# A change to a kernel

A Trainium2 kernel in Tile. Each change is traced through the code before it is run; then its result is given, and at the end why.

## The inputs

From the reference program:

~~~python
D_MODEL = 1024
BATCH = 1
SEQ = 2048
DEPTH = 1
DEC_BATCH = 8
DEC_SEQ = 1
PAST_LEN = 16384
PAGE_SIZE = 128
D_MIX = D_MODEL
C_CONV = D_MIX // 2
CONV_WIDTH = 31
DN_HEADS = 4
DN_DK = (D_MIX - C_CONV) // DN_HEADS
DN_DV = DN_DK
DN_QK = DN_HEADS * DN_DK
DN_V = DN_HEADS * DN_DV
QKV_COLS = 2 * DN_QK + DN_V
SHORT_CONV = 4
DN_CHUNK = 64
N_MEM = 256
MEM_HEADS = 4
MEM_HD = D_MODEL // MEM_HEADS
D_FF = -(-8 * D_MODEL // (3 * 256)) * 256
O_GLU_A = 0
O_GLU_B = C_CONV
O_QKV = 2 * C_CONV
O_Z = O_QKV + QKV_COLS
O_BETA = O_Z + DN_V
O_DECAY = O_BETA + DN_HEADS
IN_COLS = O_DECAY + DN_HEADS
kernel_name = 'hymba_conformer_gdn_memxattn_step'
~~~

The reference program's inputs, by name, type and shape:

~~~text
x_prompt: float32 [1, 2048, 1024]
x_sample: float32 [8, 1, 1024]
mem_prompt: float32 [1, 256, 1024]
cache_conv: float32 [1, 8, 30, 512]
state_short_conv: float32 [1, 8, 3, 1536]
state_delta: float32 [1, 8, 4, 128, 128]
cache_mem_k: float32 [1, 8, 256, 4, 256]
cache_mem_v: float32 [1, 8, 256, 4, 256]
norm_mix: float32 [1, 1024]
w_in: float32 [1, 1024, 3080]
conv_w: float32 [1, 31, 512]
conv_b: float32 [1, 512]
conv_ln_g: float32 [1, 512]
conv_ln_b: float32 [1, 512]
sc_w: float32 [1, 4, 1536]
a_log: float32 [1, 4]
dt_bias: float32 [1, 4]
dn_norm: float32 [1, 128]
w_out: float32 [1, 1024, 1024]
norm_mem_q: float32 [1, 1024]
norm_mem_kv: float32 [1, 1024]
w_mq: float32 [1, 1024, 1024]
w_mk: float32 [1, 1024, 1024]
w_mv: float32 [1, 1024, 1024]
w_mo: float32 [1, 1024, 1024]
norm_ffn: float32 [1, 1024]
w_gate: float32 [1, 1024, 2816]
w_up: float32 [1, 1024, 2816]
w_down: float32 [1, 2816, 1024]
norm_f: float32 [1024]
~~~

## The kernel

This version passes the check below. Parts that the changes do not touch are left out, as marked.

~~~python
from contextlib import ExitStack
import concourse.bass as bass
import concourse.tile as tile
from concourse import mybir
from concourse.masks import make_identity
from concourse._compat import with_exitstack
F32 = mybir.dt.float32
F32R = mybir.dt.float32r
AF = mybir.ActivationFunctionType
ALU = mybir.AluOpType
AX = mybir.AxisListType
P = 128
# ... lines 13 to 15 left out
TB = 512
# ... lines 17 to 26 left out
MH = 4
MD = 256
DFF = 2816
NF = DFF // P
# ... lines 31 to 33 left out
HALO = 32
SLACK = 2000.0
VEC = (
    ("norm_mix", KC), ("norm_mem_q", KC), ("norm_mem_kv", KC), ("norm_ffn", KC), ("conv_b", 4), ("conv_ln_g", 4),
    ("conv_ln_b", 4), ("dn_norm", 1), ("norm_f", KC),
)
PAIRS = [(b, b + 1) for b in range(0, NB, 2)]
NG = NF // 2
NW = 6
NT2 = 28
NACT = 22
DEC_A = 1
DEC_Q = (0, 13)
DEC_O = (1, 12)
# ... lines 48 to 53 stand in the diff
NPA = 5
DSL = 1000.0
NSL = 300.0
NRAW = 11
class Clock:
    def __init__(self):
        self.at = {"pe": 0.0, "act": 0.0, "dve": 0.0, "pool": 0.0, "sp": 0.0, "dma": 0.0}
        self.ready, self.used = {}, {}
        self.table = None
        self.ring, self.nbank = {}, {"mm": 3, "s": 3, "o": 1, "cv": 1}
        self.held = set()
    def when(self, aps):
        return max([self.ready.get(a.name, 0.0) for a in aps], default=0.0)
    def bank_free(self, tag):
        names, n = self.ring.get(tag, []), self.nbank[tag]
# ... lines 69 to 71 left out
        return self.used[last] + 60 if last in self.used and last not in self.held else float("inf")
    def run(self, eng, ns, ins, out, lat=70.0):
        t = max(self.at[eng], self.when(ins), self.ready.get("free " + out.name, 0.0))
        self.at[eng] = t + ns
        for a in ins:
            self.used[a.name] = max(self.used.get(a.name, 0.0), t + ns)
        self.ready[out.name] = max(self.ready.get(out.name, 0.0), t + ns + lat)
# ... lines 79 to 85 left out
class Engine:
    def __init__(self, real, name, clock):
        self.real, self.name, self.clock = real, name, clock
    def __getattr__(self, op):
        f = getattr(self.real, op)
        def call(**kw):
# ... lines 92 to 94 left out
            src = kw.get("in_", kw.get("in0"))
            n = max(elems(out), elems(src)) if src is not None else elems(out)
            if self.name == "act":
                ns = 80 + 0.86 * n + 93 * (len(ins) - 1) + (60 if kw.get("accum_out") is not None else 0)
                t = SETS.get(kw.get("func"))
# ... lines 100 to 102 left out
            elif self.name == "dve":
                fast = op in ("tensor_copy", "tensor_scalar") and src.space != bass.MemoryType.PSUM
                ptr = any(hasattr(kw.get(k), "shape") for k in ("scalar", "scalar1"))
                ns = (125 if ptr else 65) + n * (6.2 if op == "reciprocal" else 0.53 if fast else 1.05)
            else:
                ns = 300 + n * 165 if kw.get("op") == ALU.pow else 120 + n * (2.2 if op == "tensor_tensor" else 3.4)
            self.clock.run(self.name, ns, ins, out)
            if kw.get("accum_out") is not None:
                self.clock.ready[kw["accum_out"].name] = self.clock.ready[out.name]
            return r
        return call
class Sched:
# ... lines 115 to 121 left out
    def vt(self):
        return self.clock.at["pe"]
    def add(self, gen, slack=-20.0, first=False):
        lane = [gen, self.vt, gen.__name__, slack]
        self.lanes.insert(0 if first else len(self.lanes), lane)
        return lane
    def due(self, w, slack):
        if isinstance(w, tuple):
            kind, n = w
            if kind == "dve":
                return self.clock.at["dve"] <= self.vt + n
            if kind == "ps":
                return self.clock.bank_free(n) <= self.vt + 20
            return self.room[kind]() >= n
        if isinstance(w, list):
            return self.clock.when(w) + slack <= self.vt
        if callable(w):
            return w()
        return w <= self.vt
    def tick(self):
# ... lines 142 to 144 left out
        for lane in list(self.lanes):
            while lane[0] is not None and self.due(lane[1], lane[3]):
                try:
                    w = next(lane[0])
                    if isinstance(w, (int, float)):
                        w = self.vt + max(w, 1.0)
                    elif not (isinstance(w, (tuple, list)) or callable(w)):
# ... lines 152 to 159 left out
    def wait(self, until):
        while self.vt < until:
# ... lines 162 to 164 left out
            if self.vt < until:
                d = min(100.0, until - self.vt)
                self.clock.at["pe"] += d
    def until(self, cond, why):
        t0 = self.vt
        while not cond():
            assert not self.busy
            self.hook()
            self.tick()
            if not cond():
                self.clock.at["pe"] += 50.0
                if self.vt > t0 + 2e6:
                    raise RuntimeError(why)
    def finish(self, *lanes):
        for lane in lanes:
            self.until(lambda: lane[0] is None, "finish " + lane[2])
# ... lines 181 to 186 left out
def hybrid_step(ctx: ExitStack, tc: tile.TileContext, i: dict, o: list):
    nc = tc.nc
    C = Clock()
    V, A, G = Engine(nc.vector, "dve", C), Engine(nc.scalar, "act", C), Engine(nc.gpsimd, "pool", C)
    GS = nc.gpsimd
    S = Sched(C)
    def dma(out, in_, after=0.0):
        nc.sync.dma_start(out=out, in_=in_)
        n = 4
        for x in out.shape:
            n *= x
        C.at["sp"] = max(C.at["sp"] + 60, C.when([in_]), after)
        C.at["dma"] = max(C.at["dma"], C.at["sp"] + 1100) + max(n / 360.0, 60.0)
        C.ready[out.name] = max(C.ready.get(out.name, 0.0), C.at["dma"] + 1650)
        C.used[in_.name] = max(C.used.get(in_.name, 0.0), C.at["dma"])
    def mm(out, lhsT, rhs, start, stop, skip=False):
        n = elems(rhs)
        four = lhsT.dtype == F32 or n < 256
        S.wait(max(C.when([lhsT, rhs]), C.ready.get("free " + out.name, 0.0) if start else 0.0))
        nc.tensor.matmul(out, lhsT, rhs, start=start, stop=stop, skip_group_check=skip)
        C.run("pe", 3 + max(n, 64) * (4 if four else 1) / 2.4, [lhsT, rhs], out, 90.0)
    def transpose(out, in_, identity):
        S.wait(max(C.when([in_]), C.ready.get("free " + out.name, 0.0)))
        nc.tensor.transpose(out, in_, identity)
        C.run("pe", 110.0, [in_], out, 90.0)
    cst = ctx.enter_context(tc.tile_pool(name="cst", bufs=1))
    sm = ctx.enter_context(tc.tile_pool(name="sm", bufs=2))
    wpool = ctx.enter_context(tc.tile_pool(name="wpool", bufs=NW))
    rpool = ctx.enter_context(tc.tile_pool(name="rpool", bufs=NRAW))
# ... lines 216 to 219 left out
    dram = ctx.enter_context(tc.tile_pool(name="dram", bufs=1, space=bass.MemoryType.DRAM))
    W2 = 520
    uid = [0]
    def nm(s):
        uid[0] += 1
        return f"{s}_{uid[0]}"
    live = {"t2": set(), "act": set()}
    S.room = {"t2": lambda: NT2 - len(live["t2"]), "act": lambda: NACT - len(live["act"])}
    def t2(name, shape=(P, TB), dt=F32):
        n = 1
        for x in shape[1:]:
            n *= x
        t = t2pool.tile([P, W2], dt, tag="t2", name=nm(name))
        live["t2"].add(t.name)
        assert len(live["t2"]) <= NT2, sorted(live["t2"])
        v = t[: shape[0], :n]
        if len(shape) == 3:
            v = v.rearrange("p (a b) -> p a b", a=shape[1])
        return v
# ... lines 239 to 243 left out
    def drop(*tiles):
        for t in tiles:
            kind = "t2" if t.name in live["t2"] else "act"
            live[kind].remove(t.name)
    def need(kind, n):
        S.until(lambda: S.room[kind]() >= n, "need " + kind)
    def ps(name, tag="s", shape=(P, TB)):
# ... lines 251 to 253 left out
        t = psum.tile([P, 512], F32, tag=tag, name=nm(name), bufs=C.nbank[tag])
        v = t[: shape[0], :n]
        at = C.bank_free(tag)
        C.ready["free " + v.name] = 0.0 if at == float("inf") else at
        C.ring.setdefault(tag, []).append(v.name)
        if len(shape) == 3:
            v = v.rearrange("p (a b) -> p a b", a=shape[1])
        elif len(shape) == 4:
            v = v.rearrange("p (a b c) -> p a b c", a=shape[1], b=shape[2])
        return v
    def small(name, shape, tag=None, bufs=None, dt=F32):
        return sm.tile(list(shape), dt, tag=tag or name, name=nm(name), bufs=bufs)
    def const(name, shape, dt=F32):
        return cst.tile(list(shape), dt, tag=name, name=name)
# ... lines 268 to 270 left out
    x_first = [t2("xf") for _ in range(KC)]
# ... lines 272 to 275 left out
    for name, n_ in VEC:
        vcol_at[name] = rows
        rows += n_
    vcol_t = const("vcol", [P, rows])
    load_first((0,))
    dma(vcol_t, i["vec"])
    ones = const("ones", [P, P])
    GS.memset(ones, 1.0)
    ident = const("ident", [P, P])
    make_identity(nc, ident)
    ex = const("ex", [P, 13])
    GS.memset(ex[:, 0:4], 0.5)
    GS.memset(ex[:, 4:8], -1.0)
    GS.memset(ex[:, 8:13], -0.5)
    nhalf = ex[:, 8:12]
    def vcol(name, k):
        return vcol_t[:, vcol_at[name] + k : vcol_at[name] + k + 1]
    def vcols(name, n):
# ... lines 294 to 312 stand in the diff
    plan = Plan()
    def cols(w, c0):
        for half in range(2):
            plan.append((w, "c", c0, half))
    def rows_(w, r0s, c0, wd=TB):
        for r in r0s:
            plan.append((w, "r", r, c0))
    CAT = [4, 5, 6, 7, 0, 1, 2, 3]
    STEPS = ("h0", "h1", "h2", "z0", "h3", "z1", "g0", "g1", "z2", "g2", "g3", "z3")
    for pair in PAIRS:
        for st in STEPS:
            k = int(st[1])
            if st[0] == "h":
                at = [O_QKV // P + g + k for g in (H, 0, 2 * H)]
                if k == 0:
                    for half in range(2):
                        plan.extend(("w_in", "c", c0, half) for c0 in at)
# ... lines 330 to 332 left out
            elif st[0] == "z":
# ... lines 334 to 346 left out
    def square_plan(w, order, dec):
        if dec:
            for half in range(2):
                for m in range(2):
                    plan.append((w, "q", m, tuple(order[4 * half : 4 * half + 4])))
        else:
            rows_(w, order, 0)
        for m in range(2 if dec else 4, KC):
            for half in range(2):
                plan.append((w, "q", m, tuple(order[4 * half : 4 * half + 4])))
    def ffn_steps(b):
        steps = [("Q1", 0)]
        hold = HOLD if b == NB - 2 else 0
        for f in range(NF):
            if f and not early:
                steps.append(("Q1", f))
            g = NG - 2 if f == NF - 1 else f // 2 - 1 if f % 2 == 0 and 0 < f < NF - 2 else None
            if g is not None and g >= NG - hold:
                g = None
            dec = [w for w, (db, f0) in (("w_mq", DEC_Q), ("w_mo", DEC_O)) if db == b and f0 <= f < f0 + KC]
            steps += [("P5", f), ("P6", f)]
            steps += [("dec", dec[0], 2 * (f - (DEC_Q if dec[0] == "w_mq" else DEC_O)[1]) + n) for n in range(2) if dec]
            steps += [("Q2", f), ("Q3", f), ("Q7", f)]
            early = g is None and f + 1 < NF
            if early:
                steps.append(("Q1", f + 1))
            if g is not None:
                steps.append(("down", g, 0))
            steps.append(("P4", f))
            if g is not None:
                steps += [("down", g, j) for j in range(1, KC // 2)]
        if not hold and b != NB - 1:
            steps += [("down", NG - 1, j) for j in range(KC // 2)]
        return steps
    PROD = {"P5": 0, "P6": 1, "Q3": 2, "Q7": 3}
    def ffn_key(st, f):
        if st in PROD:
            return ("sums", "c", f, PROD[st])
# ... lines 385 to 412 stand in the diff
        for hp in range(2):
            rows_("wk", range(KC), hp * TB)
        square_plan("vp", list(range(KC)), False)
    out_plan(0)
    att_plan(0)
    out_plan(1)
    for b in range(NB):
        ffn_plan(b)
        if b + 1 < NB:
            att_plan(b + 1)
        if b + 2 < NB:
            out_plan(b + 2)
        elif b + 1 < NB:
            plan.extend(("w_down", "d", g, j) for g in range(NG - HOLD, NG) for j in range(KC // 2))
    plan.extend(("w_down", "d", NG - 1, j) for j in range(KC // 2))
    wsrc = dict(i)
# ... lines 429 to 505 stand in the diff
            self.pump()
# ... lines 507 to 513 stand in the diff
                self.split()
# ... lines 515 to 520 stand in the diff
    ws = WS()
    S.hook = ws.pump
    def tick():
        ws.pump()
        S.tick()
    def get_cols(w, c0):
        return [ws.get(w, "c", c0, half) for half in range(2)]
    def wk(wt, part, kc):
        return wt[kc // 4][:, part, (kc % 4) * P : (kc % 4 + 1) * P]
    def split_ps(src, dst_hi, dst_lo, scale=None):
        if scale is None:
            A.activation(out=dst_hi, in_=src, func=AF.Copy)
            V.tensor_tensor(out=dst_lo, in0=src, in1=dst_hi.bitcast(F32), op=ALU.subtract)
        else:
            A.activation(out=dst_hi, in_=src, func=AF.Copy, scale=scale)
            V.scalar_tensor_tensor(out=dst_lo, in0=src, scalar=scale, in1=dst_hi.bitcast(F32), op0=ALU.mult, op1=ALU.subtract)
# ... lines 537 to 542 left out
    def pm(name, shape=(P, TB), more=()):
        tags = ["mm", *more]
        if not any(c[0] is not None for c in convs):
            tags.append("cv")
        if not any(c[0] is not None for c in chains):
            tags.append("o")
        free_at = lambda: min(C.bank_free(t) for t in tags)
        if free_at() == float("inf"):
            S.until(lambda: free_at() < float("inf"), "bank")
        free = {t: max(C.bank_free(t), S.vt) for t in tags}
        return ps(name, min(tags, key=lambda t: free[t]), shape)
    def gemm_cols(name, wt, src, dec=False, ks=range(KC), free=2, first=0):
        spans = spans_of(dec) if dec else [(0, TB)]
        more = ["s"] if dec and ("late" not in src or "rsb" in src) else []
        pts = [pm(name, (P, hi - lo), more) for lo, hi in spans]
        for n_, k in enumerate(ks):
            if k not in src:
                S.until(lambda: k in src, "operand " + name)
            three(pts, wk(wt, 0, first + n_), wk(wt, 1, first + n_), src[k], spans, n_ == 0, n_ == len(ks) - 1)
# ... lines 562 to 564 left out
    def three(pts, wh, wl, x, spans, first, last, skip=False):
        for w_, part in ((wh, 0), (wh, 1), (wl, 0)):
            for pt, (lo, hi) in zip(pts, spans):
                mm(pt, w_, x[:, part, lo:hi], first and w_ is wh and part == 0, last and w_ is wl, skip)
    def square(x, n=TB):
        j = t2("sqj")[:, :n]
        A.activation(out=j, in_=x, func=AF.Square, scale=1.0 / 32.0)
        return j
    def rstd(sqs, n):
# ... lines 574 to 577 left out
        for t in range(nt):
            for k, s_ in enumerate(sqs):
# ... lines 580 to 584 left out
        G.tensor_tensor(out=r, in0=m, in1=ex[:, 8 : 8 + nt], op=ALU.pow)
        yield r
        return r
    def spread(r, n, both=False, spare=RES):
# ... lines 589 to 598 left out
        A.activation(out=rb_, in_=pb, func=AF.Copy)
# ... lines 600 to 603 left out
    def norm_raw(xs, gain, res, keep, split=True, rows_too=False, adder=None, spare=RES):
        acc = None
        for k, (ok, x) in enumerate(xs):
# ... lines 607 to 609 left out
            if split:
                yield ("act", 1)
                a = act("hT")
                split_ps(x, a[:, 0, :TB], a[:, 1, :TB], scale=None if gain is None else vcol(gain, k))
# ... lines 614 to 618 left out
            if acc is None:
                acc = j
            else:
                (adder or (G if k < KC - 1 else V)).tensor_tensor(out=acc, in0=acc, in1=j, op=ALU.add)
# ... lines 623 to 627 left out
    def norm_in(b, res, go=1):
# ... lines 629 to 631 left out
        for k in range(KC):
            while len(xs) < min(k + 4, KC):
                yield ("t2", 1 + RES)
# ... lines 635 to 642 left out
            yield ("t2", 1 + RES)
            j = square(x)
            drop(x)
            if acc is None:
                acc = j
            else:
                G.tensor_tensor(out=acc, in0=acc, in1=j, op=ALU.add)
# ... lines 650 to 653 left out
    def norm_mem(res):
        acc = None
        for j in range(KC // 2):
            yield ("t2", 2 + RES)
# ... lines 658 to 667 left out
            if acc is None:
                acc = sq
            else:
                G.tensor_tensor(out=acc, in0=acc, in1=sq, op=ALU.add)
                drop(sq)
        res["rs"] = yield from rstd([acc[:, c * NM : (c + 1) * NM] for c in range(2)], NM)
    def tiny_bcast_rsqrt(sq, n, groups, scale, eps, name):
        yield ("ps", "s")
        pc = ps(name + "c", shape=(P, 1))
        for g, s_ in enumerate(sq):
# ... lines 678 to 681 left out
        G.tensor_tensor(out=r[:n, :], in0=m[:n, :], in1=ex[:n, 8:9], op=ALU.pow)
# ... lines 683 to 697 left out
    def ride1(h, a):
        hi, lo = a[:, 0, TB : TB + DEC], a[:, 1, TB : TB + DEC]
        V.tensor_copy(out=hi, in_=h)
        V.tensor_tensor(out=lo, in0=h, in1=hi.bitcast(F32), op=ALU.subtract)
# ... lines 702 to 704 left out
    def dec_split(h, hd):
        n = h.shape[1]
        V.tensor_copy(out=hd[:, :n, 0:DEC], in_=h)
        V.tensor_tensor(out=hd[:, :n, DEC:16], in0=h, in1=hd[:, :n, 0:DEC].bitcast(F32), op=ALU.subtract)
# ... lines 709 to 727 left out
    def softplus_g(x, shape, out):
        n = shape
        def s_(name):
            return small("sp" + name, n)
# ... lines 732 to 734 left out
        A.activation(out=e, in_=nx, func=AF.Exp)
# ... lines 736 to 740 left out
        s2 = s_("s2")
# ... lines 742 to 754 left out
    def dec_mixer():
        yield ("t2", 1 + RES)
        tmp = t2("dtmp", (P, 64, DEC))
        def part(lo, n):
            return tmp[:, lo : lo + n, :]
        u = small("ud", [P, 4, DEC], bufs=1)
        A.activation(out=u, in_=pdec[:, 4:8, :], func=AF.Sigmoid)
# ... lines 762 to 764 left out
        A.activation(out=eb[:, 4:8], in_=bdd[:, 0:4], func=AF.Sigmoid)
# ... lines 766 to 788 left out
        t_ = small("cd2", [P, 4, DEC], bufs=1)
# ... lines 790 to 806 left out
        A.activation(out=c, in_=c, func=AF.Silu)
# ... lines 808 to 821 left out
        A.activation(out=qkv, in_=qkv, func=AF.Silu)
        zd = small("zd", [P, 4, DEC], bufs=1)
        A.activation(out=zd, in_=pdec[:, 20:24, :], func=AF.Silu)
# ... lines 825 to 835 left out
        A.activation(out=eb[:, 0:4], in_=eb[:, 0:4], func=AF.Exp)
# ... lines 837 to 861 left out
        vt = t2("vt", (16, TB), dt=F32R)
# ... lines 863 to 921 left out
        A.activation(out=bds, in_=pb_, func=AF.Copy)
# ... lines 923 to 925 left out
        A.activation(out=beta, in_=bd2[:, :, 0:4], func=AF.Sigmoid)
# ... lines 927 to 942 left out
        A.activation(out=neg, in_=gcol, func=AF.Exp)
        V.tensor_scalar(out=neg, in0=neg, scalar1=-1.0, scalar2=None, op0=ALU.mult)
        egl = small("egl", [P, NT, H], bufs=NB)
        A.activation(out=egl, in_=gl, func=AF.Exp)
        egt = small("egt", [P, NT, H], bufs=NB)
        A.activation(out=egt, in_=pg[:, 1, :].rearrange("p (t h) -> p t h", h=H), func=AF.Exp)
# ... lines 949 to 957 left out
        res.update(beta=beta, g=g, gcol=gcol, neg=neg, egl=egl, egt=egt)
# ... lines 959 to 965 left out
        A.activation(out=acc, in_=um_[:, 0:TB], func=AF.Identity, scale=cw[:, ct, 0:1], bias=vcol("conv_b", ct))
# ... lines 967 to 974 left out
        A.activation(out=res, in_=acc, func=AF.Copy)
# ... lines 976 to 978 left out
    def conv_block(b):
# ... lines 980 to 983 left out
        for t in range(NT):
            sl = slice(b * TB + t * P, b * TB + (t + 1) * P)
# ... lines 986 to 1021 left out
        for pt, lo, hi in pts:
# ... lines 1023 to 1025 left out
    def short_conv(pts, hT, ch, b):
        need("t2", 2)
        raw = t2("raw", (P, TB + 3))
        acc = t2("acc")
        evac(raw[:, 3:], pts, hT)
        A.activation(out=acc, in_=raw[:, 3:], func=AF.Copy, scale=scw[:, ch, 3:4])
        G.tensor_copy(out=raw[:, 0:3], in_=halo[:, ch, :])
        G.tensor_copy(out=halo[:, ch, :], in_=raw[:, TB : TB + 3])
# ... lines 1034 to 1084 left out
    def dn_front(h, b, sc, prev, out):
# ... lines 1086 to 1093 left out
        for t_, g in ((kT, H), (qT, 0), (vT, 2 * H)):
# ... lines 1095 to 1131 left out
        G.tensor_tensor(out=s12, in0=s12, in1=ex[:, 0:12], op=ALU.pow)
        brk = small("brk", [P, NT], bufs=NFR)
        G.tensor_tensor(out=brk, in0=s12[:, 4:8], in1=beta, op=ALU.mult)
        A.activation(out=du, in_=du, func=AF.Exp)
        qg = rb.rearrange("p a b -> p (a b)")
        A.activation(out=qg, in_=qg, func=AF.Exp)
        yield [vT, s12, qg]
        G.tensor_tensor(out=qg, in0=qg, in1=qT, op=ALU.mult)
# ... lines 1140 to 1181 left out
        yield lambda: prev is None or "done" in prev
        yield [Tm, lt, W]
        u1 = u1s[0]
        def left(x, s):
            return x.rearrange("p c (b e s) -> p c b e s", e=2, s=s)[:, :, :, 0, :]
        for s in LEV:
# ... lines 1188 to 1192 left out
            V.tensor_tensor(out=left(u1, s), in0=left(pu, s), in1=msk, op=ALU.mult)
            yield u1
            yield ("ps", "s")
            pu = ps("pu2", shape=(P, NT, P))
            if s == LEV[-1]:
                for c in range(NT):
                    mm(pu[0:64, c, 64:P], u1[:, c, 0:64], W[:, c, 64:P], True, True)
                V.tensor_copy(out=W[0:64, :, 64:P], in_=pu[0:64, :, 64:P])
                break
            for c in range(NT):
                mm(pu[:, c, :], W[:, c, :], u1[:, c, :], True, True)
            V.tensor_tensor(out=left(Tm, s), in0=left(pu, s), in1=left(Tm, s), op=ALU.add)
# ... lines 1205 to 1211 left out
            A.activation(out=W, in_=pt, func=AF.Copy)
            yield W
        drop(lt, Tm)
        out.update(kd=kd, vn=vn, W=W, at=at, qg=qg, kT=kT, s12=s12, brk=brk, held=held, done=True)
    def dn_chain(h, b, f, sc, prev, out):
        yield lambda: "done" in f and (prev is None or "done" in prev)
        yield lambda: (h, b) in zdone
        neg, egt = sc["neg"][:, :, h], sc["egt"][:, :, h]
        kT, kd, vn, W, at, qg, s12, brk = (f[k] for k in ("kT", "kd", "vn", "W", "at", "qg", "s12", "brk"))
        yield ("ps", "o")
        po = ps("po", tag="o", shape=(P, NT, DK))
        C.held.add(po.name)
# ... lines 1224 to 1241 left out
            Sn = sm.tile([P, DK], F32, tag=f"S{h}", name=nm("S"), bufs=2)
# ... lines 1243 to 1252 left out
        fronts.pop()
        osc = t2("osc", (P, NT, DK))
        cq = small("cq", [P, NT])
        G.tensor_scalar(out=cq, in0=s12[:, 8:12], scalar1=float(DK) ** -0.5, scalar2=None, op0=ALU.mult)
        fc = small("fc", [P, NT])
        G.tensor_tensor(out=fc, in0=cq, in1=cq, op=ALU.mult)
        G.tensor_tensor(out=fc, in0=fc, in1=m4, op=ALU.mult)
        G.tensor_scalar(out=fc, in0=fc, scalar1=1.0 / DK, scalar2=1e-6, op0=ALU.mult, op1=ALU.add)
        G.tensor_tensor(out=fc, in0=fc, in1=nhalf, op=ALU.pow)
        G.tensor_tensor(out=fc, in0=fc, in1=cq, op=ALU.mult)
        yield fc
        V.tensor_tensor(out=osc, in0=po, in1=bc(fc, 2, [P, NT, DK]), op=ALU.mult)
        C.held.remove(po.name)
        out["done"] = True
        yield ("t2", 1 + RES)
# ... lines 1268 to 1282 left out
    def mem_t(kv, hf, mt, res):
# ... lines 1284 to 1294 left out
        for hh in range(2):
            a = res[2 * hf + hh]
            hi, lo = (a[:, l, :TB].rearrange("p (c m) -> p c m", c=2)[:, :, mt * P : (mt + 1) * P] for l in range(2))
            split_ps(pt[:, 2 * hh : 2 * hh + 2, :], hi, lo)
        res["n"] = res.get("n", 0) + 1
    kv_done, act_keep, fronts = [], [0], []
    xt_ = {}
    def load_x(b, cat=None):
        xs = []
        yield lambda: cat is None or len(cat) == KC
        for k in range(KC):
            yield ("t2", 1 + RES)
# ... lines 1307 to 1309 left out
    def cat_prep(b, res):
        order = [4, 5, 6, 7, 0, 1, 2, 3]
        for kc in order:
# ... lines 1313 to 1322 left out
            A.activation(out=a[:, 0, :TB], in_=c, func=AF.Copy)
            V.tensor_tensor(out=a[:, 1, :TB], in0=c, in1=a[:, 0, :TB].bitcast(F32), op=ALU.subtract)
            drop(c)
            if b == 0:
                yield lambda: ldm[0] is None
# ... lines 1328 to 1330 left out
    S.add(norm_raw([(0, lambda k=k: x_first[k]) for k in range(KC)], "norm_mix", hT, False, rows_too=True, adder=V), 300.0)
    ws.limit = 3
    ws.pump()
    load_first((1, 2, 3))
    ws.limit = 6
    ws.pump()
    load_first((4, 5, 6, 7))
    ws.limit = len(plan.raws)
# ... lines 1339 to 1363 left out
    A.activation(out=nea, in_=nea, func=AF.Exp)
    V.tensor_scalar(out=nea, in0=nea, scalar1=-1.0, scalar2=None, op0=ALU.mult)
    wbd = const("wbd", [P, KC, 16], F32R)
    A.activation(out=wbd[:, :, 0:8], in_=wraw, func=AF.Copy)
    V.tensor_tensor(out=wbd[:, :, 8:16], in0=wraw, in1=wbd[:, :, 0:8].bitcast(F32), op=ALU.subtract)
    drop(wraw)
    halo = const("halo", [P, 12, 3])
    GS.memset(halo, 0.0)
    Sst = {}
    for h in range(H):
        Sst[h] = sm.tile([P, DK], F32, tag=f"S{h}", name=nm("S"), bufs=2)
        GS.memset(Sst[h], 0.0)
    uT = [dram.tile([P, HALO + SEQ], F32, tag=f"uT{k}", name=f"uT{k}") for k in range(4)]
    cvT = dram.tile([4, P, SEQ], F32, tag="cvT", name="cvT")
    catc = dram.tile([4, P, SEQ], F32, tag="catc", name="catc")
    catT = [catc[k] for k in range(4)] + [dram.tile([P, SEQ], F32, tag=f"catT{k}", name=f"catT{k}") for k in range(4, 8)]
    qkvd = {(ch, b): dram.tile([P, TB], F32, tag=f"q{ch}_{b}", name=f"q{ch}_{b}") for ch in range(12) for b in range(NB)}
# ... lines 1381 to 1387 stand in the diff
    zl = [dram.tile([32, 2064], F32, tag=f"zl{k}", name=f"zl{k}") for k in range(NZ)]
    zw = [dram.tile([32, 2064], F32, tag=f"zw{k}", name=f"zw{k}") for k in range(NZ)]
    zt_ = [dram.tile([32, 2064], F32, tag=f"zt{k}", name=f"zt{k}") for k in range(NZ)]
    qdd = dram.tile([DEC, D], F32, tag="qdd", name="qdd")
    zt = t2("zt", (P, 516))
    GS.memset(zt, 0.0)
    for k in range(4):
        dma(uT[k][:, 0:HALO], zt[:, 0:HALO])
    for k in range(NZ):
        for z in (zw[k], zt_[k]):
            dma(z.rearrange("a b -> (a b)").rearrange("(p x) -> p x", p=P), zt)
    drop(zt)
    u1s = [const("u1", [P, NT, P])]
# ... lines 1401 to 1404 left out
    def before(d, b, h):
        return d.get((b - 1, h) if b % 2 else (b + 1, h - 1) if h else (b - 1, H - 1))
    def first_items(items, hT):
        pts = [ps("hd", tag="mm") for _ in items]
        wts = [[], [], []]
        for half in range(2):
            for n_, (_, c0, _) in enumerate(items):
                wts[n_].append(ws.get("w_in", "c", c0, half))
            for kc in range(4 * half, 4 * half + 4):
                S.until(lambda: kc in hT, "first norm")
                for n_, pt in enumerate(pts):
                    three([pt], wk(wts[n_], 0, kc), wk(wts[n_], 1, kc), hT[kc], [(0, TB)], kc == 0, kc == KC - 1)
                    tick()
        for pt, (_, _, then) in zip(pts, items):
# ... lines 1419 to 1438 left out
    def glub_then(k):
        def then(b, pts, dp):
# ... lines 1441 to 1444 left out
            evac(sg, pts, hTs[b], AF.Sigmoid)
            G.tensor_tensor(out=sg, in0=sg, in1=hTs[b]["rsb"], op=ALU.mult)
        return then
    def glua_then(k):
        def then(b, pts, dp):
            if b == DEC_A:
                V.tensor_copy(out=pdec[:, k, :], in_=dp)
            sg = sgs_.pop(b)
            for pt, lo, hi in pts:
                V.tensor_tensor(out=sg[:, lo:hi], in0=pt, in1=sg[:, lo:hi], op=ALU.mult)
            dma(uT[k][:, HALO + b * TB : HALO + (b + 1) * TB], sg)
            udone.add((k, b))
            if b == NB - 1:
                S.add(conv_tail(k, sg))
# ... lines 1459 to 1464 stand in the diff
        if pair[0] == 0:
            hTs[1] = {"late": True}
            S.add(norm_in(1, hTs[1], lambda: KC - 1 in hT), NSL, True)
        for st in STEPS:
            if st == STEPS[-KA]:
                act_keep[0] = NACT
            if st == STEPS[1]:
                act_keep[0] = 0
            if st == STEPS[-NAHEAD] and pair != PAIRS[-1]:
                nxt = (pair[0] + 2, pair[1] + 2)
                hTs.update((b, {"late": True}) for b in nxt)
                S.add(chain_of(*[norm_in(b, hTs[b]) for b in nxt]), NSL, True)
            k = int(st[1])
            if st[0] == "h":
                items = [("hd", O_QKV // P + g + k, q_then(g + k)) for g in (H, 0, 2 * H)]
            elif st[0] == "z":
# ... lines 1481 to 1483 left out
            if st == "h0":
                if pair[0] == 0:
                    wts = first_items(items, hT)
                else:
                    wts = [[], [], []]
                    for half in range(2):
                        for n_, (_, c0, _) in enumerate(items):
                            wts[n_].append(ws.get("w_in", "c", c0, half))
                for b in pair[pair[0] == 0 :]:
                    if b == DEC_A:
                        S.until(lambda: hdn_ready and KC - 1 in hTs[b], "decode norm")
                        dec_ride(hdn, hTs[b])
                    for wt, (name, c0, then) in zip(wts, items):
                        then(b, *gemm_cols(name, wt, hTs[b], b == DEC_A, free=2 if b == pair[1] else 0))
                for b in pair:
                    S.add(scalars(b, hTs[b], scs_[b]), SLACK)
                    convs.append(S.add(conv_block(b), SLACK))
            elif st == STEPS[-2]:
                late = [(get_cols("w_in", it[1]), it) for it in items]
            elif st == STEPS[-1]:
# ... lines 1504 to 1513 left out
            if st[0] == "h":
                for b in pair:
                    S.add(dn_front(k, b, scs_[b], before(fr_, b, k), fr_[b, k]), SLACK)
                    chains.append(S.add(dn_chain(k, b, fr_[b, k], scs_[b], before(ch_, b, k), ch_[b, k]), SLACK))
            if st == "g0" and pair == PAIRS[-1]:
                mT = {}
                S.add(norm_mem(mT), NSL, True)
        if DEC_A in pair:
            ldm = S.add(dec_mixer(), SLACK)
        for b in pair:
            S.until(lambda: "beta" in scs_[b], "scalars")
# ... lines 1525 to 1529 left out
    S.until(lambda: KC - 1 in mT, "mem norm")
    kvT = [{}, {}]
    for wi, w in enumerate(("w_mk", "w_mv")):
        for hf in range(2):
            pts = [ps("mkv", tag="mm") for mt in range(2)]
            for kc in range(KC):
                wt = ws.get(w, "r", kc, hf * TB)
# ... lines 1537 to 1543 left out
            for mt in range(2):
                need("t2", 2)
                kv = t2("kv")
                S.until(lambda: "rs" in mT, "mem norm")
                A.activation(out=kv, in_=pts[mt], func=AF.Copy, scale=mT["rs"][:, mt : mt + 1])
                dst = o[5 + wi][0, 0].rearrange("m h e -> m (h e)")
                dma(dst[mt * P : (mt + 1) * P, hf * TB : (hf + 1) * TB], kv)
                S.add(mem_t(kv, hf, mt, kvT[wi]), SLACK)
    drop(*[mT["tile", j] for j in range(KC // 2)])
    ws.pool_lo = None
    def joined(dst, rows, c0, pt, scale=None):
        need("t2", 1)
        y = t2("jn")
        if scale is None:
            A.activation(out=y, in_=pt, func=AF.Copy)
        else:
            A.activation(out=y, in_=pt, func=AF.Copy, scale=scale)
        dma(dst[0, rows * P : (rows + 1) * P, c0 : c0 + TB], y)
        drop(y)
    S.until(lambda: kvT[0].get("n") == 4, "keys")
    for dh in range(2):
        for hp in range(2):
            wts = [ws.get("w_mqT", "r", e, dh * TB) for e in range(4 * hp, 4 * hp + 4)]
            for k in range(4):
# ... lines 1568 to 1574 left out
                joined(wsrc["wk"], 4 * dh + k, hp * TB, pt, vcol("norm_mem_q", 4 * dh + k))
            ws.free(4)
    drop(*[kvT[0][h] for h in range(MH)])
    S.until(lambda: kvT[1].get("n") == 4, "values")
    for h in range(MH):
        for dh in range(2):
            wts = [ws.get("w_mo", "r", 2 * h + c, dh * TB) for c in range(2)]
            for mc in range(2):
# ... lines 1583 to 1590 left out
                joined(wsrc["vp"], 2 * h + mc, dh * TB, pt)
# ... lines 1592 to 1594 left out
    def add_x(xs, m, pts, dp):
        for pt, lo, hi in pts:
            V.tensor_tensor(out=xs[m][:, lo:hi], in0=pt, in1=xs[m][:, lo:hi], op=ALU.add)
        if dp is not None:
            V.tensor_tensor(out=xd[:, m, :], in0=dp, in1=xd[:, m, :], op=ALU.add)
    def square_gemm(w, src, order, xs, done, dec, apart):
# ... lines 1601 to 1603 left out
        def others():
            own = all(kc in src for kc in order) and xs()
            return (["s"] if own else []) + (["cv", "o"] if own or apart() else [])
        for m in range(n0):
            if m == n0 - 1:
                S.until(lambda: any(C.bank_free(t) < 1e12 for t in ("mm", *others())), "fourth bank")
            pts.append([pm("rg", (P, hi - lo), others() if len(spans) * m + k > 2 else []) for k, (lo, hi) in enumerate(spans)])
        for n_, kc in enumerate(order):
            if not dec:
                wt = ws.get(w, "r", kc, 0)
            elif n_ % 4 == 0:
                wts = [ws.get(w, "q", m, tuple(order[n_ : n_ + 4])) for m in range(n0)]
            S.until(lambda: kc in src, "operand " + w)
            for m in range(n0):
                t_, at = (wts[m], n_ % 4) if dec else (wt, m)
                wh, wl = t_[:, 0, at * P : (at + 1) * P], t_[:, 1, at * P : (at + 1) * P]
                three(pts[m], wh, wl, src[kc], spans, n_ == 0, n_ == KC - 1)
                if n_ == KC - 1:
                    S.until(lambda: xs(), "x")
                    add_x(xs(), m, *parts(pts[m], dec))
                    done.add(m)
# ... lines 1625 to 1627 left out
            elif n_ % 4 == 3:
                ws.free(n0)
        for m in range(n0, KC):
            wt = [ws.get(w, "q", m, tuple(order[4 * half : 4 * half + 4])) for half in range(2)]
            add_x(xs(), m, *gemm_cols("rg", wt, src, dec, order))
            done.add(m)
        drop(*[src[kc] for kc in order])
# ... lines 1635 to 1637 left out
    def dec_row(w, n, hd, then, at=[]):
        hf, kc = n // KC, n % KC
        if kc == 0:
            S.until(lambda: not any(c[0] is not None for c in convs) and C.bank_free("cv") < 1e12, "bank")
            at[:] = [ps("dr", "cv", (16, TB))]
        wt = ws.get(w, "r", kc, hf * TB)
# ... lines 1644 to 1647 left out
        if kc == KC - 1:
            need("t2", 1)
            r = t2("dr", (16, TB))
            A.activation(out=r, in_=at[0], func=AF.Copy)
# ... lines 1652 to 1671 left out
    def dec_attend():
# ... lines 1673 to 1676 left out
        for b in range(DEC):
            for hf in range(2):
                yield ("t2", 3 + RES)
# ... lines 1680 to 1704 left out
        A.activation(out=pe, in_=psc, func=AF.Exp, scale=1.0 / 16.0, bias=mx, accum_out=sd)
# ... lines 1706 to 1714 left out
        for mc in range(2):
            GS.memset(pbs[mc].bitcast(F32), 0.0)
            src = pp[:, mc, :].rearrange("p (b h) -> p b h", h=MH)
            for l in range(2):
                first = pbs[mc][:, 0:504].rearrange("p (b x) -> p b x", x=72)
                last = pbs[mc][:, 504:512].unsqueeze(1)
                for v, sv in ((first, src[:, 0:7, :]), (last, src[:, 7:8, :])):
                    hi = v[:, :, 0:MH]
# ... lines 1723 to 1727 left out
        for hf in range(2):
            yield ("ps", "o")
            po = ps("podd", tag="o", shape=(64, TB))
            for b in range(DEC):
                for mc in range(2):
                    yield ("t2", 3 + RES)
                    vt, vh, vl = t2("vtd"), t2("vth", dt=F32R), t2("vtl", dt=F32R)
# ... lines 1735 to 1790 left out
    def norm_res(xs, done, gain, res, rows_too, split=True):
# ... lines 1792 to 1904 left out
    def ffn_norm(b, done, op):
# ... lines 1906 to 1910 left out
        def parts_of(a, src, lo=None):
            hi, lo = a[:, 0, : src.shape[1]], a[:, 1, : src.shape[1]]
            A.activation(out=hi, in_=src, func=AF.Copy)
            V.tensor_tensor(out=lo, in0=src, in1=hi.bitcast(F32), op=ALU.subtract)
        for k in range(4):
# ... lines 1916 to 1927 left out
            ts = [t2("tt", (P, 520)) for _ in range(2)]
# ... lines 1929 to 1936 left out
            for name, src in (("x0", x0a), ("x1", x1[:, : 2 * w]), ("t12", ts[0][:, : 2 * w]), ("t34", ts[1][:, : 2 * w])):
# ... lines 1938 to 1940 left out
                    op["tiles"].append(a)
                if name == "x0":
# ... lines 1943 to 1947 left out
                    hi, lo = (a[:, l, at : at + w] for l in range(2))
# ... lines 1949 to 1958 left out
    def ffn(b, op, go_on):
# ... lines 1960 to 2009 left out
                    drop(*op["tiles"])
# ... lines 2011 to 2018 left out
        def add_half(m, pts):
            for n_, pt in enumerate(pts):
                lo, hi = n_ * TB // 2, (n_ + 1) * TB // 2
# ... lines 2022 to 2098 left out
    ops = {b: {"tiles": []} for b in range(NB)}
# ... lines 2100 to 2102 left out
    def output(b):
        done = set()
# ... lines 2105 to 2117 left out
        ws.pool_lo, ws.ahead = "near", 8
        rest = ffn(b, ops[b], go[b])
        ws.pool_lo, ws.ahead = False, 4
# ... lines 2121 to 2175 left out
    for k, shape in enumerate(_OUTS):
# ... lines 2177 to 2181 left out
~~~

## The check

Each version is built for the chip and then run in the instruction-level simulator with its race detector on. The run must end, and the outputs must be finite and agree with the reference within bounds. A version can fail by a data race, a semaphore race, a deadlock, NaN or inf, wrong values, a read of memory that it has not written, or a refusal by the build. The simulator fills memory that was never written with NaN and refuses most reads of bytes that still belong to an earlier tile. Tile gives a tile its slot at its first write; tiles of one tag take their slots in the order in which the code first writes them, while other ready work may be reordered; a deadlock over slots is found when the kernel is built.

## Change 1, to the kernel above

~~~diff
--- before.py
+++ after.py
@@ -48,6 +48,7 @@
 DEC_F = 2
 HOLD = 3
 RES = 5
+SUMS_AT, SUMS_GAP = 40000.0, 10000.0
 NAHEAD = 3
 NFR = 3
 KA = 5
@@ -294,19 +295,12 @@
         return vcol_t[:, vcol_at[name] : vcol_at[name] + n]
     class Plan(list):
         def __init__(self):
-            self.raws, self.raw_of, self.uses = [], [], []
-        def raw(self, *what):
-            self.raws.append(what)
-            self.uses.append(0)
-            if what[0] == "sum":
-                for k in what[1:3]:
-                    self.uses[k] += 1
-            return len(self.raws) - 1
-        def append(self, key, raw=None):
+            self.raws, self.raw_of = [], []
+        def append(self, key):
             super().append(key)
-            raw = self.raw("dma", *key) if raw is None else raw
-            self.raw_of.append(raw)
-            self.uses[raw] += 1
+            self.raw_of.append(len(self.raws))
+            if key[0] != "sums":
+                self.raws.append(key)
         def extend(self, keys):
             for key in keys:
                 self.append(key)
@@ -385,28 +379,13 @@
         w, half = {"Q1": ("w_gate", 0), "Q2": ("w_gate", 1), "P4": ("w_up", 1)}[st]
         return (w, "c", f, half)
     def ffn_plan(b):
-        at = {}
         for st, f, *j in ffn_steps(b):
             if st == "down":
                 plan.append(("w_down", "d", f, j[0]))
             elif st == "dec":
                 plan.append((f, "r", j[0] % KC, j[0] // KC * TB))
-            elif b:
+            else:
                 plan.append(ffn_key(st, f))
-            else:
-                if st == "Q1":
-                    plan.append(ffn_key(st, f))
-                    at["Q1", f] = plan.raw_of[-1]
-                    continue
-                if st == "P5":
-                    u1, u0 = (plan.raw("dma", "w_up", "c", f, half) for half in (1, 0))
-                    g0, g1 = at["Q1", f], plan.raw("dma", "w_gate", "c", f, 1)
-                    s1 = plan.raw("sum", u0, u1, f, 0)
-                    s2 = plan.raw("sum", s1, g0, f, 1)
-                    at = {**at, "Q2": g1, "P4": u1, "P5": s1, "P6": s2}
-                    at["Q3"] = plan.raw("sum", g1, s2, f, 2)
-                    at["Q7"] = plan.raw("sum", g0, u0, f, 3)
-                plan.append(ffn_key(st, f), at[st])
     def out_plan(b):
         square_plan("w_out", CAT, b == 0)
     def att_plan(b):
@@ -429,77 +408,66 @@
     class WS:
         def __init__(self):
             self.ld = self.sp = self.gt = self.fr = 0
-            self.raw, self.done, self.tiles = {}, {}, {}
+            self.raw, self.done, self.tiles, self.ends = {}, {}, {}, {}
+            self.cut = 0
             self.limit = len(plan.raws)
-            self.left = list(plan.uses)
             self.pool_lo = True
             self.ahead = 4
         def may_load(self, far=None):
             j = self.ld
-            if j >= self.limit or (j >= NRAW and self.left[j - NRAW]):
+            if j >= self.limit or j >= self.cut + NRAW:
                 return False
-            if far is None:
-                if self.sp < len(plan) and j >= plan.raw_of[self.sp] + self.ahead:
-                    return False
-                return plan.raws[j][0] == "dma" or C.when([self.raw[k] for k in plan.raws[j][1:3]]) <= S.vt
-            return True
-        def used(self, k):
-            self.left[k] -= 1
-            self.done[k] = max(self.done.get(k, 0.0), C.used[self.raw[k].name])
-            if not self.left[k]:
-                del self.raw[k]
+            return far is not None or self.sp >= len(plan) or j < plan.raw_of[self.sp] + self.ahead
         def engine(self, pool_ns=1300.0):
             return G if C.at["pool"] < S.vt + pool_ns else V
         def load(self):
             j = self.ld
-            how, *what = plan.raws[j]
+            w, kind, a, b_ = plan.raws[j]
             r = rpool.tile([P, TB], F32, tag="raw", name=nm("raw"))
             fr = self.done.get(j - NRAW, 0.0)
-            if how == "sum":
-                x, y, f, k = what
-                self.engine(2600.0).tensor_tensor(out=r, in0=self.raw[x], in1=self.raw[y], op=ALU.add)
-                dma(wsrc["sums"][f, k], r)
-                self.used(x)
-                self.used(y)
+            src = wsrc[w]
+            if kind in "cd":
+                dma(r, src[a, b_], fr)
+            elif kind == "q":
+                k0 = b_[0]
+                src = src[0, k0 * P : (k0 + 4) * P, a * P : (a + 1) * P].rearrange("(k p) c -> p k c", p=P)
+                dma(r.rearrange("p (k c) -> p k c", k=4), src, fr)
             else:
-                w, kind, a, b_ = what
-                src = wsrc[w]
-                if kind in "cd":
-                    dma(r, src[a, b_], fr)
-                elif kind == "q":
-                    k0 = b_[0]
-                    src = src[0, k0 * P : (k0 + 4) * P, a * P : (a + 1) * P].rearrange("(k p) c -> p k c", p=P)
-                    dma(r.rearrange("p (k c) -> p k c", k=4), src, fr)
-                else:
-                    dma(r, src[0, a * P : (a + 1) * P, b_ : b_ + TB], fr)
+                dma(r, src[0, a * P : (a + 1) * P, b_ : b_ + TB], fr)
             self.raw[j] = r
             self.ld += 1
         def split(self):
             j = self.sp
-            k = plan.raw_of[j]
-            r = self.raw[k]
             t = wpool.tile([P, 2, TB], F32R, tag="w", name=nm("w"))
-            A.activation(out=t[:, 0, :], in_=r, func=AF.Copy)
+            self.tiles[j] = t
+            self.sp += 1
+            if plan[j][0] == "sums":
+                _, _, f, k = plan[j]
+                dma(t, wsrc["sums"][f, k], self.ends.get(j - NW, 0.0))
+                return
+            r = self.raw.pop(plan.raw_of[j])
             if self.pool_lo == "near":
                 eng = self.engine()
             elif self.pool_lo is None:
                 eng = G if max(C.at["pool"], S.vt) + 600 < max(C.at["dve"], S.vt) else V
             else:
                 eng = G if (self.pool_lo or any(c[0] is not None for c in convs)) and j > 9 else V
+            A.activation(out=t[:, 0, :], in_=r, func=AF.Copy)
             eng.tensor_tensor(out=t[:, 1, :], in0=r, in1=t[:, 0, :].bitcast(F32), op=ALU.subtract)
-            self.tiles[j] = t
-            self.sp += 1
-            self.used(k)
+            self.done[plan.raw_of[j]] = C.used[r.name]
+            self.cut += 1
         def pump(self):
             while self.may_load():
                 self.load()
-            while (
-                self.sp < len(plan) and plan.raw_of[self.sp] < self.ld and self.sp < self.fr + NW
-                and C.when([self.raw[plan.raw_of[self.sp]]]) <= S.vt
-            ):
+            while self.sp < len(plan) and self.sp < self.fr + NW and self.ready():
                 self.split()
                 while self.may_load():
                     self.load()
+        def ready(self):
+            if plan[self.sp][0] == "sums":
+                return True
+            k = plan.raw_of[self.sp]
+            return k < self.ld and C.when([self.raw[k]]) <= S.vt
         def get(self, *key):
             j = self.gt
             assert plan[j] == key, (plan[j], key)
@@ -507,7 +475,7 @@
             if self.sp <= j and self.sp >= self.fr + NW:
                 S.until(lambda: self.sp < self.fr + NW, "weight slots")
             while self.sp <= j:
-                while self.ld <= plan.raw_of[self.sp]:
+                while plan[self.sp][0] != "sums" and self.ld <= plan.raw_of[self.sp]:
                     assert self.may_load(True), "raw slots"
                     self.load()
                 assert self.sp < self.fr + NW, "weight slots"
@@ -515,6 +483,7 @@
             self.gt += 1
             return self.tiles.pop(j)
         def free(self, n):
+            self.ends.update((self.fr + k, S.vt) for k in range(n))
             self.fr += n
             self.pump()
     convs, chains = [], []
@@ -1381,7 +1350,7 @@
     zd = {(h, b): dram.tile([P, TB], F32, tag=f"z{h}_{b}", name=f"z{h}_{b}") for h in range(H) for b in range(NB)}
     udone, cat_done, sdone, zdone = set(), set(), set(), set()
     wsrc["wk"] = dram.tile([1, D, D], F32, tag="wk", name="wk")
-    wsrc["sums"] = dram.tile([NF, 4, P, TB], F32, tag="sums", name="sums")
+    wsrc["sums"] = dram.tile([NF, 4, P, 2, TB], F32R, tag="sums", name="sums")
     wsrc["vp"] = dram.tile([1, D, D], F32, tag="vp", name="vp")
     gcd = [dram.tile([NT, H, P], F32, tag=f"gcd{k}", name=f"gcd{k}") for k in range(NB)]
     NZ = 3
@@ -1459,6 +1428,29 @@
             else:
                 drop(sg)
         return then
+    def sums():
+        yield SUMS_AT
+        for f in range(NF):
+            yield ("t2", 6 + RES)
+            u1, u0, g0, g1 = ts = [t2("sw") for _ in range(4)]
+            for t_, (w, half) in zip(ts, (("w_up", 1), ("w_up", 0), ("w_gate", 0), ("w_gate", 1))):
+                dma(t_, i[w][f, half])
+            for k, out, x, y in ((0, u1, u0, u1), (3, u0, g0, u0), (1, g0, u1, g0), (2, g1, g1, g0)):
+                yield [x, y]
+                G.tensor_tensor(out=out, in0=x, in1=y, op=ALU.add)
+                yield ("t2", 2 + RES)
+                hi, lo = (t2(n_, dt=F32R) for n_ in ("sh", "sl"))
+                yield out
+                A.activation(out=hi, in_=out, func=AF.Copy)
+                yield hi
+                G.tensor_tensor(out=lo, in0=out, in1=hi.bitcast(F32), op=ALU.subtract)
+                yield lo
+                for l, part in enumerate((hi, lo)):
+                    dma(wsrc["sums"][f, k][:, l], part)
+                drop(hi, lo)
+            drop(*ts)
+            yield SUMS_GAP
+    S.add(sums(), SLACK)
     hTs = {0: hT}
     scs_ = {b: {} for b in range(NB)}
     for pair in PAIRS:
~~~

### Trace

1. The diff, in its order.
 - Constants: `SUMS_AT, SUMS_GAP = 40000.0, 10000.0`, model-clock times.
 - `Plan`: `uses` and derived raws go. A key whose head is `"sums"` gets no raw, and its `raw_of` is `len(self.raws)`.
 - `ffn_plan`: block 0 now uses `ffn_key` like blocks 1 to 3.
 - `WS`: `left` is replaced by `cut`. `load` only does DMA. `split` fills a "w" slot `[P, 2, TB]` F32R either by ACT plus a subtract, or by one DMA from `wsrc["sums"]`. `ready` and `ends` are new.
 - `get`: the raw load is skipped for sums keys.
 - DRAM `sums`: `[NF, 4, P, TB]` F32 becomes `[NF, 4, P, 2, TB]` F32R.
 - New lane `sums()`: six "t2" tiles, GpSimd and ACT work, and DMAs to DRAM.

2. Raw ring. Is a raw slot still freed before its reuse? The old rule was that `left[j - NRAW]` is zero. The new one is `j >= self.cut + NRAW`, with NRAW = 11. Each non-sums key has exactly one raw, and splits run in plan order. After c raw splits, raws 0 to c-1 are consumed. Raw 0 to 10 may load with cut 0; raw 11 needs cut 1. A middle raw 100 needs cut 90, so raw 89 has been split. The last raw has index `len(raws)-1` and follows the same rule. `self.raw.pop` removes a raw at its only use. This closes by `self.cut += 1`.

3. Indices around sums keys. Take block 0 at f = 0: Q1 has raw r, P5 and P6 have `raw_of` r+1, which is the raw of Q2, then Q2 itself. For a sums key, `ready` returns True without touching `self.raw`, and `get` has `while plan[self.sp][0] != "sums" and ...`. `may_load` compares with r+1+ahead, a valid bound. If the tail of the plan held only non-raw keys, the bound would be `len(raws)`, never dereferenced. The ring closes.

4. "w" slots. `split` now sets `self.tiles[j] = t` before the DMA writes t. The first write of t still comes in the order of j, as the DMA or the ACT copy in the same call. `self.sp < self.fr + NW` keeps six slots. `ends` only feeds the timing model. Closed.

5. Algebra of the four products. Old: s1 = u0+u1 (k 0), s2 = s1+g0 (k 1), k 2 = g1+s2, k 3 = g0+u0. New order: k 0 puts u0+u1 into u1; k 3 puts g0+u0 into u0 with g0 still original; k 1 puts u1+g0 = s2 into g0; k 2 puts g1+s2 into g1. No operand is overwritten too early. `PROD` maps P5, P6, Q3, Q7 to 0, 1, 2, 3, as the table needs. The values agree.

6. Split inside the lane. `hi` is an ACT copy to F32R, and `lo` is `out - hi.bitcast(F32)` on GpSimd, all in SBUF. GpSimd touches no PSUM. Both forms appear in `split`, the subtract with G as the engine. The compute operands are legal.

7. DMA operands. The lane does
 `for l, part in enumerate((hi, lo)): dma(wsrc["sums"][f, k][:, l], part)`.
 Shapes: the destination is [128, 512] with row step 1024 elements, and the source is [128, 512]; they match. Dtypes: `part` is F32R and the destination is now F32R. `dma` is `nc.sync.dma_start(out=out, in_=in_)`, so it is issued from SP, an HWDGE queue. Is that a plain copy? The Trainium skill's page "DMA: Bandwidth & Descriptors" says that a float32r source counts as float32, so a float32r destination is always a cast. It says too that a casting DMA is for GpSimd's SWDGE alone, enforced at build time. By that rule this transfer reads float32 and writes float32r on the SP queue. It is a refused cast.

8. The reading side: `t = wpool.tile([P, 2, TB], F32R, ...)` followed by `dma(t, wsrc["sums"][f, k], ...)`. Source F32R is read as float32, destination F32R, again on `nc.sync`. It is the same cast. No `.bitcast(F32)` stands on either side in either place.

9. Does the printed old code contain a DMA with an F32R destination that would contradict this? Old `load` wrote `r`, declared F32. Old `dma(wsrc["sums"][f, k], r)` went F32 to F32. `joined` sends `y = t2("jn")`, F32, into F32 DRAM. `catc`, `uT`, `qkvd`, `zd` are F32. F32R tiles such as `wbd` and the old w tiles are filled by ACT and a subtract. `vt = t2("vt", (16, TB), dt=F32R)` has its fill left out. So no printed line shows an accepted F32R destination, while the diff introduces two.

10. Is the lane reached? `S.add(sums(), SLACK)` stands before the pair loop. `yield SUMS_AT` wakes it at model time vt + 40000. At f = 0 it needs 11 free of 28 t2 tiles, takes 4, loads them in F32 (legal), adds, splits, and then issues the DMA of step 7. If the room never came, the P5 key of block 0 would still reach the DMA of step 8 in `split`. One of the two is issued on every path to a complete build.

11. Order of write and read in DRAM. Who ensures that product (f, k) is written before `split` reads it? `ready` returns True for any sums key and nothing tests the lane's progress. The guard is only time. The mixer has 24 column tiles, 4 blocks, 24 matmuls each of about 0.216 us, near 498 us of PE time, plus memory and output stages before block 0's FFN. The lane has 40 us, then per f a 10 us gap, eight pool operations of 1246 ns (about 10 us), four ACT copies of about 0.5 us and DMA latency. At 25 to 30 us per f the total is 590 to 700 us, and later f are read later. This is plausible but unguarded under pool or t2 pressure. An overrun would read unwritten DRAM. It remains a possibility, not a certainty.

12. t2 pressure. The lane holds 4 tiles while waiting for room 7. Most lanes keep RES = 5 back, and `need` in the main path uses that reserve. A stall is conceivable, but no printed line closes such a cycle.

13. DRAM size: 22·4·128·1024·4 bytes is about 46 MB, against 24 GiB of HBM. It closes.

14. Weighing. The ring, the indices and the algebra hold. The late-sum risk of step 11 and the room risk of step 12 depend on the schedule. The float32r destinations of steps 7 and 8 on `nc.sync` come up on every path, while the kernel is being built, before any simulation. The forecast is a refusal by the build: a casting DMA on a queue that cannot cast. What doubt remains is whether the builder treats F32R to F32R as strictly as stated.

Verdict before the run: the build refuses it (chance of passing: 17 in 100).

### Result

The version was refused by the build.

~~~text
ValueError: only gpsimd can initiate dmas that cast (dtypes that differ, or float32r to float32r), but attempted to cast in_=AP(tensor=Tile(name='sh_96_566', shape=VecI64([128, 520]), dtype=dt.float32r, base_partition=0, manual_sbuf_range=None, manual_base_name=None, donated_from=None), offset=0, ap=[[520, 128], [1, 512]], const_val=None, runtime_checks=(), dep_tracking_offset=None) to out=AP(tensor=Tile(name='sums_244', shape=VecI64([22, 4, 128, 2, 512]), dtype=dt.float32r, base_partition=0, manual_sbuf_range=None, manual_base_name=None, donated_from=None), offset=0, ap=[[1024, 128], [1, 512]], const_val=None, runtime_checks=(), dep_tracking_offset=None)
  line 494, in tick: S.tick()
  line 149, in tick: w = next(lane[0])
  line 1449, in sums: dma(wsrc["sums"][f, k][:, l], part)
  line 195, in dma: nc.sync.dma_start(out=out, in_=in_)
~~~

## Trying a fix

Step 7 found this fault. The refused transfer is `part`, tile `sh_96_566`, float32r, going to `sums_244` of shape [22, 4, 128, 2, 512], also float32r, through `nc.sync.dma_start`. Step 8 names the same slip in `split`. Both transfers go through `dma`, so one queue choice there mends both.

~~~diff
--- before.py
+++ after.py
@@ -193,5 +193,5 @@
     S = Sched(C)
     def dma(out, in_, after=0.0):
-        nc.sync.dma_start(out=out, in_=in_)
+        (nc.gpsimd if out.dtype == F32R else nc.sync).dma_start(out=out, in_=in_)
         n = 4
         for x in out.shape:
~~~

Every float32r destination now goes out on the one queue the message allows, and all F32 transfers stay on `nc.sync`. The parts were already written as F32R, so the cast should keep their values. The modelled clock is unchanged. The main risk is the one of step 11: `ready` returns True for a sums key that the lane has not yet written, which would read unwritten DRAM. Lane room in "t2" is a smaller doubt. Chance of passing: 62 in 100.

The patched version produced NaN or inf.

~~~text
NonfiniteError: sums_244 has 131072 nan elements, 100%
~~~

### A second try, on top of the first

The first fault is gone: the queue choice built, and the fault of step 11 that it hid now shows. The 131072 elements are 128 x 2 x 512, one whole product (f, k) of `sums_244`, all NaN, so `split` read it before `sums()` had issued its writes. `ready` returns True for any sums key, and `SUMS_AT` orders nothing. Step 11 also counted the lane too short. `S.add(sums(), SLACK)` makes each list wait end 2000 ns late: about 3.3, 2.6 and 3.3 us per product, near 37 us for four, with loads and `SUMS_GAP` over 50 us per f, above 1.1 ms for 22. A repair must have the lane end before the first sums key can be split. Waiting ahead of the values stage does this with few "t2" tiles held; a wait inside `get` would meet the pressure of the feed-forward stage.

~~~diff
--- before.py
+++ after.py
@@ -1451,5 +1451,5 @@
             drop(*ts)
             yield SUMS_GAP
-    S.add(sums(), SLACK)
+    sum_lane = S.add(sums(), SLACK)
     hTs = {0: hT}
     scs_ = {b: {} for b in range(NB)}
@@ -1569,4 +1569,5 @@
     drop(*[kvT[0][h] for h in range(MH)])
     S.until(lambda: kvT[1].get("n") == 4, "values")
+    S.finish(sum_lane)
     for h in range(MH):
         for dh in range(2):
~~~

At that line the plan still has the 16 `w_mo` entries, then block 0's output and attention keys, before any sums key, and `split` runs at most NW = 6 entries ahead. All 88 products therefore precede their reads in program order, and Tile orders the transfers. The whole lane is near 1.2e6 ns, below the 2e6 limit of `until`. The risk is lanes holding so much "t2" that 11 free slots never come, or another fault further on. Chance of passing: 77 in 100.

The patched version passed the check.

The passing run confirms both mends together: the queue choice built in the first try, and its values were checked only now. It was not run on a chip. The patch cures both faults but adds more order than needed. "A repair must have the lane end" is false: each product need only be stored before its own key is split. The overlap of the lane with later stages is given up. `ready` still returns True untested, a place to mend. That few "t2" tiles are held there rests on left-out lines.

## Why change 1 failed

The Trainium skill's page "DMA: Bandwidth & Descriptors" gives the first rule: a float32r source is read as float32, so a float32r destination always casts, and a cast during DMA belongs to GpSimd's queue. The old kernel was protected because it kept the sums in F32 and let `split` make the F32R halves on compute engines.

The second fault lay behind the refusal. A time on the scheduler's model clock is not a dependency. Tile orders a DRAM read after the writes that the code issued before it; a read issued before its write waits for nothing and finds unwritten memory. The old kernel could not meet this: each sum was a raw of the plan, made and stored by `load`, and `split` of its key required `plan.raw_of[self.sp] < self.ld`. Block 0 split the sum from its raw tile, and `load` takes the raws in plan order, so the reads from DRAM for blocks 1 to 3 were issued after the stores. The change moved the sums into a lane and let `ready` answer without asking it.

On a chip. The build refuses this version, so no program exists and nothing reaches a chip.

The trace in hindsight. Steps 7 and 8 decided the refusal, and step 10 placed the lane's store as a route to it. The result settles step 14's doubt about F32R to F32R.

Step 11 named the second fault and left it as a possibility; the first try's run showed that it strikes. Its 25 to 30 us per f leave out the slack of 2000.0 that `due` adds to each list wait, so its total for the lane is too low. How the yields of a single tile are wrapped stands in left-out lines.

Step 12's stall did not appear in the patched version, where the main path waits for the lane ahead of the feed-forward stage. Step 9 left the fill of `vt` open.

To carry over. When a change stores float32r tiles to DRAM or loads them back, check the dtype of each DMA's destination and its issuing engine: float32r to float32r counts as a cast, and only gpsimd may start it. When a background lane writes what the main path reads, look for the line that makes the read wait until the write has been issued; a modelled time is no such line.
